# A change to a kernel

A Trainium2 kernel in raw Bass. Each change is traced through the code before it is run; then its result is given, and at the end why.

## The inputs

From the reference program:

~~~python
D_MODEL = 1024
BATCH = 1
SEQ = 256
DEPTH = 2
EPS = 1e-6
GLA_HEADS = 4
GLA_DK = 128
GLA_DV = 256
GLA_GATE_RANK = 16
GLA_GATE_TAU = 16.0
GLA_CHUNK = 64
GLA_PROJ = GLA_HEADS * (2 * GLA_DK + 2 * GLA_DV) + GLA_GATE_RANK
SWA_HEADS = 16
SWA_KV_HEADS = 4
SWA_GROUP = SWA_HEADS // SWA_KV_HEADS
SWA_HEAD_DIM = 64
SWA_WINDOW = 128
SWA_BLOCK = 128
ROT_DIM = SWA_HEAD_DIM // 4
ROPE_THETA = 500000.0
PEER_HEADS = 8
PEER_N_KEYS = 128
PEER_EXPERTS = PEER_N_KEYS * PEER_N_KEYS
PEER_TOPK = 16
PEER_QDIM = 256
PEER_BLOCK = 128
DEPTH_2 = 1
RET_HEADS = 4
RET_DK = 256
RET_DV = 256
RET_CHUNK = 128
MLA_HEADS = 8
MLA_NOPE = 128
MLA_ROPE = 64
MLA_V = 128
MLA_Q_LORA = 384
MLA_KV_LORA = 256
ATTN_BLOCK = 128
ROPE_THETA_2 = 10000.0
N_GROUPS = 4
EXPERTS_PER_GROUP = 8
TOP_K = 2
D_EXPERT = 256
RET_QK_W = RET_HEADS * RET_DK
RET_V_W = RET_HEADS * RET_DV
MLA_V_W = MLA_HEADS * MLA_V
IN_W = sum(SPLITS)
_drawn_inputs = setup_inputs
def setup_inputs(seed=0):
    out = dict(first_inputs(seed))
    for name, value in second_inputs(seed + 1).items():
        if name != "x":
            out[name + "_2"] = value
    return out
def setup_inputs(seed=0):
    import zlib
    import numpy as np
    out = dict(_drawn_inputs(seed))
    spreads = {}
    factors = {'norm_g': 3.077,
     'gla_b_g2': 3.75,
     'gla_norm_g': 5.56,
     'kv_mod_b': 4.792,
     'kv_norm_g': 8.0,
     'swa_sinks': 6.986,
     'norm1_2': 7.397,
     'norm2_2': 4.484,
     'q_norm_2': 8.0,
     'kv_norm_2': 8.0,
     'b_grp_2': 8.0,
     'b_exp_2': 6.089,
     'final_norm_2': 2.844}
    for name, (base, spread) in spreads.items():
        noise = np.random.default_rng([zlib.crc32(name.encode()), seed]).standard_normal(out[name].shape)
        drawn = base * np.exp(spread * noise) if base else spread * noise
        out[name] = __import__('jax').numpy.asarray(drawn.astype(out[name].dtype))
    for name, factor in factors.items():
        out[name] = (out[name] * factor).astype(out[name].dtype)
    return out
~~~

## The kernel

This version passes the check below. Parts that the changes do not touch are left out, as marked.

~~~python
from contextlib import ExitStack
import numpy as np
import concourse.bass as bass
from concourse import mybir
F32 = mybir.dt.float32
F32R = mybir.dt.float32r
I32 = mybir.dt.int32
U32 = mybir.dt.uint32
ALU = mybir.AluOpType
ACT = mybir.ActivationFunctionType
AX = mybir.AxisListType
P = 128
D = 1024
T = 256
DC = D // P
TT = T // P
EPS = 1e-6
GH, GDV, GC = 4, 256, 64
# ... lines 19 to 21 left out
PH, NK, TOPK = 8, 128, 16
# ... lines 23 to 25 left out
NG, EG = 4, 8
NE = NG * EG
HG = 4
NEG = -1.0e30
LOW = -3.0e38
RING = 4
# ... lines 32 to 39 stand in the diff
V_FIRST = 16
N_V = NK
V_ROWS = 3 * NK // 2
# ... lines 43 to 45 left out
MODS_GLA = (16, 56)
MODS_DOWN = ((56, 88), (104, 136))
# ... lines 48 to 50 left out
SPLIT = [(name, k) for name, first, last in
# ... lines 52 to 85 left out
SO, _ = offsets(STREAM)
MO, N_MAIN = offsets([(name, FIRST_MODS if name == "mod" else n) for name, n in STREAM
# ... lines 88 to 97 left out
def shape_constants():
# ... lines 99 to 103 left out
    c["iota"] = np.tile(r, (P, 1))
# ... lines 105 to 148 left out
def block_program(nc, stream, vecs, xin, pos, wg2, subk, consts, consts_g, consts_s, consts2, out):
    ctx = ExitStack()
    with ctx:
        def sb(name, shape, dt=F32):
            return ctx.enter_context(nc.sbuf_tensor(name, shape, dt))
        ring = [sb(f"ring{i}", [P, CH]) for i in range(RING)]
        xT = sb("xT", [P, DC, T])
        hT = sb("hT", [P, DC, T])
        modv = sb("modv", [P, 160])
        gain = sb("gain", [P, 7, 8])
        vec = sb("vec", [P, NV])
        cst = sb("cst", [P, NCST])
# ... lines 161 to 166 stand in the diff
        h_parts = sb("h_parts", [P, 2, DC, T], F32R)
        w_parts = [sb(f"w_parts{i}", [P, 2, CH // 2], F32R) for i in range(HALVES)]
        hot1 = hT[:, :, :].rearrange("p s (k n) -> p (s k) n", k=2)
        hot2 = h_parts[:, 0, :, :].rearrange("p s (k n) -> p (s k) n", k=2)
        a_parts = sb("a_parts", [P, 2, 2, T], F32R)
# ... lines 172 to 178 left out
        bank = [ctx.enter_context(nc.psum_tensor(f"bank{i}", [P, 512], F32)) for i in range(8)]
        root = bank[6][:, T:2 * T]
        def V(name):
            return vec[:, VO[name][0]:VO[name][1]]
        def C(name):
            return cst[:, CO[name][0]:CO[name][1]]
        ident, ones, iota = C("ident"), C("ones"), C("iota")
        one_col = C("cols")[:, 4:5]
        eps_col = C("cols")[:, 6:7]
# ... lines 188 to 198 left out
        def sem(name):
            if name not in sems:
                sems[name] = ctx.enter_context(nc.semaphore(name))
            return sems[name]
        counts = {}
        def signal(name):
            counts[name] = counts.get(name, 0) + 1
# ... lines 206 to 213 stand in the diff
        def squared(u, c):
            return DC * NORMS.index(u) + c + 1
        def results(u, c=DC - 1):
            return DC * RESULTS.index(u) + c + 1
        def scaled(u, c):
            return DC * SCALED.index(u) + c + 1
# ... lines 220 to 227 left out
        def tile_of(name):
            return bank[tile_no[name] % 4]
        def full_sem(name):
            return full[tile_no[name] % 4]
        def filled(name):
            return tile_no[name] // 4 + 1
        def free_sem(name):
            return free[tile_no[name] % 4]
        def freed(name):
            return tile_no[name] // 4 + 2
        class Bag:
            pass
        G, R, A, S, M, E, B, G2 = (Bag() for _ in range(8))
        G2.r2 = None
        ph = Place(8 * CH)
        G.gl = ph(T)
        G.wg2 = ph(4 * P)
        G.cst = ph(NCG)
        G.q = ph(GH * T).rearrange("p (h t) -> p h t", h=GH)
        G.k = ph(GH * T).rearrange("p (h t) -> p h t", h=GH)
        G.kd = ph(GH * T).rearrange("p (h t) -> p h t", h=GH)
        G.z = ph(GH * T).rearrange("p (h t) -> p h t", h=GH)
        G.b = ph(GH * T).rearrange("p (h t) -> p h t", h=GH)
        G.e = ph(GH * T).rearrange("p (h t) -> p h t", h=GH)
        G.e2 = ph(GH * T).rearrange("p (h t) -> p h t", h=GH)
        G.dec = ph(GH * NCH).rearrange("p (h n) -> p h n", h=GH)
        G.v = ph(2 * D).rearrange("p (a n) -> p a n", a=2)
        G.kt = ph(GH * T).rearrange("p (h b k) -> p h b k", h=GH, b=2)
        G.sm = ph(GH * T).rearrange("p (h t) -> p h t", h=GH)
        G.st = ph(GH * 2 * GDV).rearrange("p (h s e) -> p h s e", h=GH, s=2)
        G.sq = ph(4 * T).rearrange("p (h e t) -> p h e t", h=2, e=2)
        G.r = ph(GH * T).rearrange("p (h t) -> p h t", h=GH)
        G.og = ph(8 * T).rearrange("p (c t) -> p c t", c=8)
        G.o = ph(8 * T).rearrange("p (c t) -> p c t", c=8)
        ph = Place(ROUTE_TILE * T)
        R.subk = ph(2 * NK).rearrange("p (f n) -> p f n", f=2)
        R.q = ph(16 * T).rearrange("p (j t) -> p j t", j=16)
        R.s = ph(TT * 16 * NK).rearrange("p (a g n) -> p a g n", a=2, g=16)
        R.s2 = ph(16 * NK).rearrange("p (g n) -> p g n", g=16)
        R.v = ph(TT * 256).rearrange("p (a g k) -> p a g k", a=2, g=16)
        R.ix = ph(TT * 256).rearrange("p (a g k) -> p a g k", a=2, g=16)
        R.ixf = ph(TT * 256).rearrange("p (a g k) -> p a g k", a=2, g=16)
        R.cand = R.q[:, 0:8, :]
        R.cand2 = R.q[:, 8:16, :]
        R.cs = ph(128).rearrange("p (h k) -> p h k", h=PH)
        R.ci = ph(128).rearrange("p (h k) -> p h k", h=PH)
        R.ca = ph(128)
        R.cb = ph(128)
        R.caf = ph(128)
        R.cbf = ph(128)
        R.sum = ph(16)
        R.pick = ph(TT * 3 * 128).rearrange("p (a k n) -> p a k n", a=2, k=3)
        W = arena[:, 0:NK * T].rearrange("p (i t) -> p i t", i=NK)
        B.y = arena[:, 0:4 * 512].rearrange("p (a n) -> p a n", a=4)
# ... lines 282 to 297 left out
        M.cst = ph(NC2)
        M.perm = M.cst[:, C2O["perm_m"][0]:C2O["perm_m"][1]]
        M.q = ph(8 * T).rearrange("p (c t) -> p c t", c=8)
        M.k = ph(8 * T).rearrange("p (c t) -> p c t", c=8)
        M.v = ph(TT * D).rearrange("p (a n) -> p a n", a=2)
        M.g = ph(8 * T).rearrange("p (c t) -> p c t", c=8)
        M.gr = ph(8 * T).rearrange("p (c t) -> p c t", c=8)
        M.gm = ph(8 * T).rearrange("p (c t) -> p c t", c=8)
        M.cq = ph(3 * T).rearrange("p (c t) -> p c t", c=3)
        M.ckv = ph(2 * T).rearrange("p (c t) -> p c t", c=2)
        M.kp = ph(3 * T).rearrange("p (c t) -> p c t", c=3)
        M.sqc = ph(3 * T).rearrange("p (c t) -> p c t", c=3)
        M.sqk = ph(2 * T).rearrange("p (c t) -> p c t", c=2)
        M.s = ph(RH * 384).rearrange("p (h t) -> p h t", h=RH)
        M.sq = A.p[:, 0:6, :].rearrange("p h k -> p (h k)")[:, 0:8 * T].rearrange("p (c t) -> p c t", c=8)
        G2.r2 = ph(T)
        M.r = ph(RH * T).rearrange("p (h t) -> p h t", h=RH)
        M.y = ph(8 * T).rearrange("p (c t) -> p c t", c=8)
        M.t = A.p[:, 10:16, :].rearrange("p h k -> p (h k)")[:, 0:8 * T].rearrange("p (c t) -> p c t", c=8)
        M.sq2 = M.g
        M.qn, M.kn, M.vm = M.q, M.k, M.v
        M.qp = M.s[:, 0:3, :].rearrange("p h t -> p (h t)")[:, 0:4 * T].rearrange("p (c t) -> p c t", c=4)
        M.mg = M.g
# ... lines 321 to 352 left out
        def v_used(sp, n, c, it=0):
# ... lines 354 to 389 left out
        def _(sp):
# ... lines 391 to 424 left out
            def v_loads(l):
                n, base, seg = f"p{l}", SO[f"peer{l}_v"][0], MODS_DOWN[l]
# ... lines 427 to 468 left out
            kv = after_v[0] + RING
# ... lines 470 to 506 left out
                mm.then_inc(sem("square_sum"), 1)
        def project_norm(pe, name, src, tile, u, made=None, between={}):
# ... lines 509 to 607 left out
        def mods_pe(pe, seg, g):
            parts = mod_parts(seg)
            pe.wait_ge(sem("mod_made"), mod_number(8 * g + 8))
            t = open_tile(f"mods{g}")
            pe.wait_ge(free_sem(f"mods{g}"), freed(f"mods{g}") - 1)
            for i in range(8):
                part = parts[(8 * g + i - seg[0]) % len(parts)]
                column(pe, t[:, i:i + 1], part).then_inc(sem("mod_column"), 1)
            column(pe, t[:, 8:9], ones).then_inc(full_sem(f"mods{g}"), 1)
# ... lines 617 to 637 left out
        def gla_pe(pe):
# ... lines 639 to 691 left out
            for h in range(GH):
                pe.wait_ge(sem("g_sq"), h + 1)
                t = open_tile(f"g_ss{h}")
                pe.wait_ge(free_sem(f"g_ss{h}"), freed(f"g_ss{h}") - 1)
                for e in range(2):
                    mm = pe.matmul(t[:, 0:T], ones, G.sq[:, h % 2, e, :], start=(e == 0), stop=(e == 1))
                mm.then_inc(full_sem(f"g_ss{h}"), 1)
            for g in (3, 4):
                mods_pe(pe, MODS_GLA, g)
            project_norm(pe, "gla_out", G.o, "g_out", "0b", lambda q: (sem("g_y"), q // 2 + 1))
# ... lines 702 to 712 stand in the diff
                        pe.wait_ge(free_sem(f"{n}_q15"), freed(f"{n}_q15"))
                    t = open_tile(f"{n}_s{a}{h}")
                    pe.wait_ge(free_sem(f"{n}_s{a}{h}"), freed(f"{n}_s{a}{h}") - 1)
                    for half in range(2):
# ... lines 717 to 725 stand in the diff
                for k in range(3):
                    mm = pe.transpose(bank[4 + a][:, k * P:(k + 1) * P], R.pick[:, a, k, :], ident)
                mm.then_inc(sem(f"{n}_turned"), 1)
            up_pe(pe, l, ROUTE_TILE, NK)
            pe.sem_inc(sem(f"{n}_hot_free"), GROUPS)
            pe.sem_inc(sem(f"{n}_table_free"), GROUPS)
            pe.sem_inc(sem(f"{n}_parts_free"), HALVES)
# ... lines 733 to 741 stand in the diff
                        mm = pe.matmul(bank[4 + k][:, (s % 4) * P:(s % 4 + 1) * P], hot2[:, s, :].bitcast(F32),
                                       hot1[:, s, :], start=True, stop=True)
                    mm.then_inc(sem(f"{n}_hot_free"), 1)
            pe.wait_ge(sem(f"{n}_table_free"), GROUPS + T // 4)
            pe.wait_ge(sem(f"{n}_hot_free"), GROUPS + T // 4)
            pe.sem_inc(sem(f"{n}_parts_free"), DHALVES - HALVES)
# ... lines 748 to 754 stand in the diff
                for k in range(4):
                    for j in range(2):
                        half = 2 * k + j
                        pe.wait_ge(sem(f"{n}_low"), it * 8 + (half + 1))
                        w = w_parts[half % HALVES]
# ... lines 760 to 767 left out
                        mm.then_inc(sem(f"{n}_half_free"), 1)
        def down_pe(pe, l):
# ... lines 770 to 775 left out
            with pe.Fori(0, NK // 16) as it:
                for k in range(16):
                    for e in range(2):
                        half = 2 * k + e
                        pe.wait_ge(sem(f"{n}_low"), it * 32 + (2 * NK + half + 1))
# ... lines 781 to 788 left out
                    if k % 4 == 3:
                        m = k // 4
                        pe.wait_ge(sem("mod_made"), it * 4 + (mod_number(MODS_DOWN[l][0]) + m + 1))
                        column(pe, bank[0][:, bass.ds(it * 4 + m, 1)], mod_parts(MODS_DOWN[l])[m]).then_inc(sem("mod_column"), 1)
# ... lines 793 to 800 stand in the diff
                    mm = pe.transpose(t[:, a * P:(a + 1) * P], B.y[:, 2 * a + c // 4, (c % 4) * P:(c % 4 + 1) * P],
                                      ident)
                mm.then_inc(full_sem(f"{n}_y{c}"), 1)
                if c >= 2:
                    square_sum_pe(pe, u, c - 2)
            for c in (DC - 2, DC - 1):
                square_sum_pe(pe, u, c)
        def scores_pe(pe, n, heads, scores):
            for h in range(heads):
                t = open_tile(f"{n}_s{h}")
                pe.wait_ge(free_sem(f"{n}_s{h}"), freed(f"{n}_s{h}") - 1)
                mm = scores(h, t)
                mm.then_inc(full_sem(f"{n}_s{h}"), 1)
# ... lines 814 to 981 left out
        def moe_pe(pe):
# ... lines 983 to 1017 left out
            def down(k, step, hidden, summed):
                pe.wait_ge(sem("e_hlow"), hidden)
                for f in range(2):
                    for e in range(2):
                        half = 2 * (k + f) + e
                        pe.wait_ge(sem("e_low"), step(half + 1))
                        if f == 0:
                            pe.wait_ge(sem("e_summed"), summed + 2 * (e + 1))
# ... lines 1026 to 1042 left out
                    down(k + 4, step, it * 4 + (2 + j), it * 16 + 4 * (j + 1))
            for e in (30, 31):
                up(e % 2, 6 * e - 2, same)
# ... lines 1046 to 1052 stand in the diff
            gla_pe(pe)
            peer_pe(pe, 0)
            swa_pe(pe)
# ... lines 1056 to 1062 stand in the diff
                act.activation(hT[:, c, :], xT[:, c, :], ACT.Square).then_inc(sem("norm_squares"), 1)
                if u == "mid":
                    act.activation(M.sq2[:, c, :], xT[:, c, :], ACT.Square, scale=V("fing")[:, c:c + 1])\
                       .then_inc(sem("mid_squares"), 1)
        def split_high(act, name, k, j):
            half = split_half(name, k, j)
            act.wait_ge(landed_sem(name, k), landed_at(name, k))
            if half >= HALVES:
                act.wait_ge(sem("x_passed"), half - HALVES + 2)
            act.activation(split_parts(name, k, j)[:, 0, :], slot(name, k)[:, j * 512:(j + 1) * 512], ACT.Copy).then_inc(sem("x_high"), 1)
        def evict_split(act, work):
            for i, (_, evict) in enumerate(work):
                high = work[i + 2][0] if i + 2 < len(work) and work[i + 2][0] in SPLIT else None
# ... lines 1076 to 1087 left out
        def root_act(act, u, r):
            if u in MEANS:
                n = r.shape[1] if len(r.shape) == 3 else 1
                act.wait_ge(sem("norm_mean"), MEANS.index(u) + 1)
                act.activation(r, mean[:, 0, :] if n == 1 else mean[:, 0:n, :], ACT.Ln).then_inc(signal("norm_ln"), 1)
            else:
                act.wait_ge(sem("square_sum"), NORMS.index(u) + 1)
                act.activation(r, bank[7][:, 0:T], ACT.Ln, scale=1.0 / D, bias=eps_col).then_inc(signal("norm_ln"), 1)
            act.wait_ge(sem("norm_ln"), signalled("norm_ln"))
            act.activation(r, r, ACT.Exp, scale=-0.5).then_inc(sem("norm_root"), 1)
# ... lines 1098 to 1100 left out
                act.wait_ge(sem("norm_scaled"), scaled(u, c))
                act.activation(dst[:, c, :], dst[:, c, :], ACT.Identity, bias=shifts[:, c:c + 1]).then_inc(sem("norm_result"), 1)
        def copy_act(act, dst, name, src=None, func=ACT.Copy):
            act.wait_ge(full_sem(name), filled(name))
            t = tile_of(name)
            act.activation(dst, t[:, 0:T] if src is None else src(t), func).then_inc(free_sem(name), 1)
            act.wait_ge(free_sem(name), freed(name))
        def mod_act(act):
            act.activation(cact[:, 0:8], V("c"), ACT.Sigmoid).then_inc(signal("csig"), 1)
            act.wait_ge(sem("csig"), signalled("csig"))
            act.activation(cact[:, 8:16], V("c2"), ACT.Sigmoid).then_inc(signal("csig"), 1)
# ... lines 1112 to 1118 left out
        def gla_act(act):
# ... lines 1120 to 1125 left out
            act.activation(G.e, G.e, ACT.Sigmoid, scale=-1.0).then_inc(signal("g_act"), 1)
            act.wait_ge(sem("g_act"), signalled("g_act"))
            act.activation(G.e, G.e, ACT.Ln).then_inc(signal("g_ln"), 1)
            act.wait_ge(sem("g_ln"), signalled("g_ln"))
            for nh in range(2):
                for a in range(TT):
                    copy_act(act, G.v[:, a, nh * 512:(nh + 1) * 512], f"g_v{nh}{a}", lambda t: t[:, :])
            for c in range(8):
# ... lines 1134 to 1139 stand in the diff
                    act.wait_ge(full_sem(f"g_ss{h - 2}"), filled(f"g_ss{h - 2}"))
# ... lines 1141 to 1154 stand in the diff
                act.wait_ge(landed[slot_], landing)
                for j in range(2):
                    half = 2 * i_k + j
                    act.wait_ge(sem(f"{n}_half_free"), count + (j + 1))
                    act.activation(w_parts[half % HALVES][:, 0, :], ring[slot_][:, j * 512:(j + 1) * 512],
                                   ACT.Copy).then_inc(sem(f"{n}_high"), 1)
            def gelu(i, k, count):
                act.wait_ge(sem(f"{n}_half_free"), HALVES + count)
# ... lines 1163 to 1170 stand in the diff
                with act.Fori(first // 8, last // 8) as it:
                    for k in range(8):
                        gelu(bass.ds(it * 8 + k, 1), k % 4, it * 16 + 2 * (k + 1))
                        high((k + 3) % 8, it * 16 + 2 * (k + 3), it * 32 + tile_at(k + 3), base)
            for i in range(NK - 8, NK):
# ... lines 1176 to 1179 left out
            for it in range(T // TURN):
                for i, k in enumerate(SCALED_G):
                    act.wait_ge(sem(f"{n}_diff"), it * GROUPS + (k + 1))
                    part = hot1[:, 4 * k:4 * k + 4, :]
                    act.activation(part, part, ACT.Abs).then_inc(sem(f"{n}_abs"), 1)
                    act.wait_ge(sem(f"{n}_abs"), it * len(SCALED_G) + (i + 1))
                    for s in range(4 * k, 4 * k + 4):
                        tok = slice(it * TURN + s, it * TURN + s + 1)
# ... lines 1188 to 1193 stand in the diff
                for j in range(2):
                    half = 2 * k + j
                    act.wait_ge(sem(f"{n}_parts_free"), it * 32 + (half + 1))
                    act.activation(d_parts[half % DHALVES][:, 0, :], v_slot(l, c)[:, j * 512:(j + 1) * 512],
                                   ACT.Copy).then_inc(sem(f"{n}_high"), 1)
                if k == 0:
                    act.wait_ge(sem(f"{n}_table_free"), GROUPS + T // 4)
# ... lines 1201 to 1206 left out
            with act.Fori(0, NK // 16 - 1) as it:
                for k in range(16, 32):
                    down_high(k, it)
# ... lines 1210 to 1216 stand in the diff
            for g in range(heads // HG):
                act.wait_ge(sem(f"{n}_max"), g + 1)
                gs = slice(g * HG, (g + 1) * HG)
                if sinks:
                    act.activation(A.m[:, :, gs], A.m[:, :, gs], ACT.Exp).then_inc(signal("w_sink"), 1)
# ... lines 1222 to 1228 left out
        def attention_copies_act(act, n, heads, outp):
            def out(h):
                act.wait_ge(full_sem(f"{n}_o{h}"), filled(f"{n}_o{h}"))
                outp(h, tile_of(f"{n}_o{h}")).then_inc(free_sem(f"{n}_o{h}"), 1)
                act.wait_ge(free_sem(f"{n}_o{h}"), freed(f"{n}_o{h}"))
            for h in range(heads):
                if h >= 2:
                    act.wait_ge(full_sem(f"{n}_o{h - 2}"), filled(f"{n}_o{h - 2}"))
# ... lines 1237 to 1259 left out
                    act.wait_ge(sem("norm_mean"), MEANS.index(u) + 1)
                    act.activation(r, mean[:, i, :], ACT.Ln).then_inc(signal("norm_ln"), 1)
            def roots():
                act.wait_ge(sem("norm_ln"), signalled("norm_ln"))
                for r in (rs[:, :], G2.r2):
                    act.activation(r, r, ACT.Exp, scale=-0.5).then_inc(sem("norm_root"), 1)
# ... lines 1266 to 1347 left out
        def _(act):
# ... lines 1349 to 1369 left out
            shift_act(act, "kv", mod(48))
            swa_act(act)
            squares_act(act, "1b", "w_out")
            root_act(act, "1b", rs[:, :])
            act.dma_start(R.subk, subk[:, 2:4, :]).then_inc(sem("p1_subk"), 16)
# ... lines 1375 to 1382 stand in the diff
            squares_act(act, "2b", "mix")
            root_act(act, "2b", rs[:, :])
# ... lines 1385 to 1387 left out
            root_act(act, "out", rs[:, :])
        def mean_dve(dve, i, total, width, done, count):
            dve.tensor_scalar(mean[:, i, :], total, 1.0 / width, EPS, ALU.mult, ALU.add).then_inc(done, 1)
            dve.wait_ge(done, count)
        def root_dve(dve, u, r, t, n=1, out=None, m=None):
            if m is None:
                m = mean[:, 0, :] if n == 1 else mean[:, 0:n, :]
            dve.wait_ge(sem("norm_root"), ROOTS.index(u) + 1)
            dve.tensor_tensor(t, r, r, ALU.mult).then_inc(signal("dve_step"), 1)
            dve.wait_ge(sem("dve_step"), signalled("dve_step"))
            dve.scalar_tensor_tensor(t, t, -0.5, m, ALU.mult, ALU.mult).then_inc(signal("dve_step"), 1)
            dve.wait_ge(sem("dve_step"), signalled("dve_step"))
            dve.scalar_tensor_tensor(r if out is None else out, t, 1.5, r, ALU.add, ALU.mult).then_inc(signal("dve_step"), 1)
            dve.wait_ge(sem("dve_step"), signalled("dve_step"))
        def inv_root_dve(dve, u, r, t, tiles, width):
            for i, tile in enumerate(tiles):
                dve.wait_ge(full_sem(tile), filled(tile))
                mean_dve(dve, i, tile_of(tile)[:, 0:T], width, free_sem(tile), freed(tile))
            dve.sem_inc(sem("norm_mean"), 1)
            root_dve(dve, u, r, t, len(tiles))
        def norm_root_dve(dve, u):
            dve.wait_ge(sem("norm_ln"), ROOTS.index(u) + 1)
            mean_dve(dve, 0, bank[7][:, 0:T], D, signal("dve_step"), signalled("dve_step"))
            root_dve(dve, u, rs[:, :], hT[:, DC - 1, :], out=None if u == "mid" else root)
        def scale_dve(dve, gains, name, dst=None):
            dst = hT if dst is None else dst
            for c in range(DC):
# ... lines 1415 to 1435 stand in the diff
                cs = slice(4 * j, 4 * j + 4)
                dve.wait_ge(sem("norm_result"), results(u, 4 * j + 3))
                dve.tensor_copy(h_parts[:, 0, cs, :], src[:, cs, :]).then_inc(signal("dve_step"), 1)
                dve.wait_ge(sem("dve_step"), signalled("dve_step"))
                dve.tensor_tensor(h_parts[:, 1, cs, :], src[:, cs, :], h_parts[:, 0, cs, :].bitcast(F32),
                                  ALU.subtract).then_inc(sem(f"{n}_hparts"), 1)
        def split_lows(dve, name, k):
            for j in range(2):
                w = split_parts(name, k, j)
                dve.wait_ge(sem("x_high"), split_half(name, k, j) + 1)
                dve.tensor_tensor(w[:, 1, :], slot(name, k)[:, j * 512:(j + 1) * 512], w[:, 0, :].bitcast(F32),
                                  ALU.subtract).then_inc(sem("x_low"), 1)
        def update_dve(dve, tile, gate, chunks=range(DC)):
            for c in chunks:
                dve.wait_ge(full_sem(f"{tile}{c}"), filled(f"{tile}{c}"))
                t = tile_of(f"{tile}{c}")
                dve.scalar_tensor_tensor(xT[:, c, :], t[:, 0:T], gate[:, c:c + 1], xT[:, c, :],
                                                      ALU.mult, ALU.add).then_inc(free_sem(f"{tile}{c}"), 1)
                dve.wait_ge(free_sem(f"{tile}{c}"), freed(f"{tile}{c}"))
        def wrap(dve, r, tmp):
            for op, lim, step in ((ALU.is_gt, PI_IN, -TWO_PI), (ALU.is_lt, -PI_IN, TWO_PI)):
                dve.tensor_scalar(tmp, r, lim, step, op, ALU.mult).then_inc(signal("dve_step"), 1)
                dve.wait_ge(sem("dve_step"), signalled("dve_step"))
                dve.tensor_tensor(r, r, tmp, ALU.add).then_inc(signal("dve_step"), 1)
                dve.wait_ge(sem("dve_step"), signalled("dve_step"))
            dve.tensor_scalar(r, r, PI_IN, -PI_IN, ALU.min, ALU.max).then_inc(signal("dve_step"), 1)
            dve.wait_ge(sem("dve_step"), signalled("dve_step"))
# ... lines 1463 to 1477 left out
                    dve.tensor_tensor(buf[:, 0:w], buf[:, 0:w], buf[:, w:2 * w], ALU.add).then_inc(signal("dve_step"), 1)
# ... lines 1479 to 1544 left out
        def gla_dve(dve):
# ... lines 1546 to 1589 left out
            for n in range(NCH - 1):
                for h in range(GH):
                    dve.wait_ge(full_sem(f"g_u{n}{h}"), filled(f"g_u{n}{h}"))
# ... lines 1593 to 1601 left out
                    dve.sem_inc(sem("g_state"), 1)
            dve.wait_ge(sem("dve_step"), signalled("dve_step"))
            for h in range(GH):
                dve.wait_ge(sem("g_sq"), h + 1)
# ... lines 1606 to 1615 stand in the diff
            update_dve(dve, "g_out", mod(16))
        def peer_dve(dve, l):
            n = f"p{l}"
            iota16 = bank[7][:, 0:TOPK]
            values_p = bank[7][:, TOPK:TOPK + 256].rearrange("p (g k) -> p g k", g=16)
# ... lines 1621 to 1626 left out
            dve.tensor_copy(iota16, iota[:, 0:TOPK]).then_inc(signal("dve_step"), 1)
            dve.wait_ge(sem("dve_step"), signalled("dve_step"))
            for a in range(TT):
                v, ix, ixf = R.v[:, a], R.ix[:, a].bitcast(U32), R.ixf[:, a]
                for g in range(16):
                    if g % 2 == 0:
                        dve.wait_ge(free_sem(f"{n}_s{a}{g // 2}"), freed(f"{n}_s{a}{g // 2}"))
# ... lines 1634 to 1720 left out
                dve.tensor_tensor(w3, w3,
                                            R.sum[:, 8:16].unsqueeze(2).broadcast_to([P, PH, TOPK]), ALU.mult).then_inc(signal(f"{n}_picked"), 1)
                dve.wait_ge(sem(f"{n}_picked"), signalled(f"{n}_picked"))
            for a in range(TT):
                dve.wait_ge(sem(f"{n}_turned"), a + 1)
                dve.tensor_copy(route[:, :, a * P:(a + 1) * P],
                                bank[4 + a][:, 0:384].rearrange("p (k t) -> p k t", k=3)).then_inc(sem(f"{n}_route"), 1)
            dve.wait_ge(sem(f"{n}_route"), TT)
            dve.tensor_scalar(mean[:, 3, :], route[:, 2, :], -1.0, None, ALU.mult).then_inc(sem(f"{n}_negated"), 1)
            dve.wait_ge(sem(f"{n}_gelu"), NK)
            def apply_tables(it, k):
                dve.wait_ge(sem(f"{n}_hot_free"), it * GROUPS + (GROUPS + k + 1))
                part = W[:, :, bass.ds(it * TURN + 4 * k, 4)]
                dve.tensor_tensor(part, part, bank[4 + k][:, :].rearrange("p (t i) -> p i t", t=4),
                                  ALU.mult).then_inc(sem(f"{n}_table_free"), 1)
            iota_p, gates_p = bank[0][:, 0:P], bank[0][:, P:P + T]
            dve.tensor_copy(iota_p, iota)
            dve.tensor_copy(gates_p, route[:, 2, :]).then_inc(signal("dve_step"), 1)
            dve.wait_ge(sem("dve_step"), signalled("dve_step"))
            def ones2(it, k):
                dve.wait_ge(sem(f"{n}_hot_free"), it * GROUPS + (k + 1))
# ... lines 1742 to 1765 stand in the diff
                    dve.wait_ge(sem(f"{n}_high"), it * 32 + (2 * NK + half + 1))
                    w = d_parts[half % DHALVES]
                    dve.tensor_tensor(w[:, 1, :], v_slot(l, k)[:, j * 512:(j + 1) * 512],
                                      w[:, 0, :].bitcast(F32), ALU.subtract).then_inc(sem(f"{n}_low"), 1)
                dve.wait_ge(sem(f"{n}_ahigh"), it * 16 + (k + 1))
                dve.tensor_tensor(a_parts[:, k % 2, 1, :], W[:, bass.ds(it * 16 + k, 1), :].rearrange("p i t -> p (i t)"),
                                  a_parts[:, k % 2, 0, :].bitcast(F32), ALU.subtract).then_inc(sem(f"{n}_gated"), 1)
            for k in range(16):
                down_low(k)
            with dve.Fori(0, NK // 16 - 1) as it:
# ... lines 1776 to 1785 stand in the diff
                gs = slice(g * HG, (g + 1) * HG)
                for h in range(g * HG, (g + 1) * HG):
                    dve.wait_ge(full_sem(f"{n}_s{h}"), filled(f"{n}_s{h}"))
                    t = tile_of(f"{n}_s{h}")
                    dve.scalar_tensor_tensor(A.p[:, h, :], t[:, 0:384], scale, mask, ALU.mult, ALU.add)\
                       .then_inc(free_sem(f"{n}_s{h}"), 1)
                dve.wait_ge(free_sem(f"{n}_s{h}"), freed(f"{n}_s{h}"))
# ... lines 1793 to 1795 left out
                if sinks is not None:
# ... lines 1797 to 1801 left out
                    dve.tensor_tensor(A.m[:, :, gs], sk, A.m[:, :, gs], ALU.subtract).then_inc(sem(f"{n}_max"), 1)
# ... lines 1803 to 1858 left out
        def mix_dve(dve):
# ... lines 1860 to 1863 left out
            def rotation(name, x):
# ... lines 1865 to 1867 left out
                def ready():
# ... lines 1869 to 2076 left out
        def peer_pool(pool, l):
            n, base = f"p{l}", MO[f"peer{l}_u"][0]
            with pool.Fori(0, NK // 4) as it:
                for k in range(4):
                    for j in range(2):
# ... lines 2082 to 2084 left out
                        pool.tensor_tensor(w[:, 1, :], ring[(base + k) % RING][:, j * 512:(j + 1) * 512],
                                           w[:, 0, :].bitcast(F32), ALU.subtract).then_inc(sem(f"{n}_low"), 1)
            pool.wait_ge(sem(f"{n}_route"), TT)
            with pool.Fori(0, T // TURN) as it:
                for k in range(GROUPS):
                    pool.wait_ge(sem(f"{n}_hot_free"), it * GROUPS + (k + 1))
# ... lines 2091 to 2096 stand in the diff
            c_b = cact[:, 0:8].unsqueeze(2).broadcast_to([P, DC, P])
            c2_b = cact[:, 8:16].unsqueeze(2).broadcast_to([P, DC, P])
            for lo, hi, c in ((0, 2, c_b), (2, 8, c2_b if l else c_b)):
# ... lines 2100 to 2103 left out
        def moe_pool(pool):
            for k in range(4):
                for j in range(2):
# ... lines 2107 to 2109 left out
                    pool.tensor_tensor(w[:, 1, :], ring[moe_slot(k)[0]][:, j * 512:(j + 1) * 512],
                                       w[:, 0, :].bitcast(F32), ALU.subtract).then_inc(sem("e_first_low"), 1)
            pool.wait_ge(sem("norm_result"), results("2b"))
            pool.memset(B.y, 0.0).then_inc(sem("e_zeroed"), 1)
            mods_pool(pool, MODS_MOE, 1)
        def mod_pool(pool, seg, i, j, c_b, it=None):
            buf, part = mod_buffers(seg)[j % 2], mod_parts(seg)[i % len(mod_parts(seg))]
# ... lines 2117 to 2182 left out
def layout(x):
    S = {}
# ... lines 2185 to 2236 left out
    V = {"mod_b": cols(x["mod_b"][0], x["kv_mod_b"], x["mod_b"][1], x["b_ada_2"]), "ng0a": cols(x["norm_g"][0, 0]),
# ... lines 2238 to 2264 left out
~~~

## The check

Each version is built for the chip and then run in the instruction-level simulator with its race detector on. The run must end, and the outputs must be finite and agree with the reference within bounds. A version can fail by a data race, a semaphore race, a deadlock, NaN or inf, wrong values, a read of memory that it has not written, or a refusal by the build. The simulator fills memory that was never written with NaN and refuses most reads of bytes that still belong to an earlier tile. The race detector takes semaphore waits and drains, with what follows from them, as order. Queue order serves between TensorE's matmuls and transposes, except in the row-tile case below; on another engine it does not order a compute instruction's write after an earlier compute instruction's read, whatever the distance. It also counts as data races, when nothing orders them, two engines on one PSUM bank and 32-partition quadrant, reads included; two matmuls from different row tiles of one tiling mode into one bank and quadrant; and two Pool instructions in which different Q7 cores both read or both write the same 16 partitions, the cores being counted from each operand's start partition. A wait on an engine's compute instruction covers its earlier compute instructions. Most reads of SBUF or PSUM bytes last written under another tensor's name are refused, padding included.

## Change 1, to the kernel above

~~~diff
--- before.py
+++ after.py
@@ -32,8 +32,9 @@
 HALVES = 4
 TURN = 16
 GROUPS = TURN // 4
-SCALED_G = (0, 2, 3)
-PICKED_G = 1
+SCALED_G = (0, 2)
+PICKED_G = (1, 3)
+RELU_G = 3
 CH = 1024
 DHALVES = 8
 DRING = 8
@@ -161,6 +162,7 @@
         rope_c = sb("rope_c", [P, T])
         rope_s = sb("rope_s", [P, T])
         cact = sb("cact", [P, 16])
+        warm = sb("warm", [P, 1])
         rs = sb("rs", [P, T])
         mean = sb("mean", [P, 4, T])
         route = mean[:, 0:3, :]
@@ -206,8 +208,8 @@
             return sem(name)
         def signalled(name):
             return counts[name]
-        ROOTS = ["0a", "g", "0b", "kv", "1b", "mid", "2a", "cq", "ckv", "r", "2b", "out"]
-        MEANS = ["g", "2a", "cq", "ckv", "r"]
+        ROOTS = ["0a", "g0", "g1", "0b", "kv", "1b", "2a", "mid", "cq", "ckv", "r", "2b", "out"]
+        MEANS = ["g0", "g1", "mid", "2a", "cq", "ckv", "r"]
         NORMS = ["0a", "0b", "kv", "1b", "mid", "2b", "out"]
         RESULTS = ["0a", "0b", "kv", "1a", "1b", "2a", "2b", "out"]
         SCALED = ["0a", "0b", "kv", "1a", "1b", "2a", "2b"]
@@ -702,11 +704,12 @@
         def peer_pe(pe, l):
             n = f"p{l}"
             project_all(pe, f"peer{l}_q", 16, hT, f"{n}_q", f"{l}b", f"{n}_hparts")
-            if l == 0:
-                for g in (5, 6):
-                    mods_pe(pe, MODS_GLA, g)
+            pe.sem_inc(sem(f"{n}_half_free"), HALVES)
             pe.wait_ge(sem(f"{n}_subk"), 16)
             for a in range(TT):
+                if l == 0 and a == 1:
+                    for g in (5, 6):
+                        mods_pe(pe, MODS_GLA, g)
                 for h in range(PH):
                     pe.wait_ge(free_sem(f"{n}_q{2 * h + 1}"), freed(f"{n}_q{2 * h + 1}"))
                     if h == 0:
@@ -717,9 +720,8 @@
                         mm = pe.matmul(t[:, half * NK:(half + 1) * NK], R.q[:, 2 * h + half, a * P:(a + 1) * P],
                                        R.subk[:, half, :], start=True, stop=True)
                     mm.then_inc(full_sem(f"{n}_s{a}{h}"), 1)
-            if l == 0:
-                pe.wait_ge(free_sem("mods6"), freed("mods6"))
-            pe.sem_inc(sem(f"{n}_half_free"), HALVES)
+            for h in range(PH - 4, PH):
+                pe.wait_ge(free_sem(f"{n}_s{TT - 1}{h}"), freed(f"{n}_s{TT - 1}{h}"))
             up_pe(pe, l, 0, ROUTE_TILE)
             pe.wait_ge(sem(f"{n}_picked"), TT)
             for a in range(TT):
@@ -733,9 +735,12 @@
             with pe.Fori(0, T // TURN) as it:
                 for k in range(GROUPS):
                     pe.wait_ge(sem(f"{n}_table_free"), it * GROUPS + (k + 1))
-                    pe.wait_ge(sem(f"{n}_hot2"), it * GROUPS + (k + 1))
-                    if k == PICKED_G:
-                        pe.wait_ge(sem(f"{n}_picked_hot"), it + 1)
+                    if k == RELU_G:
+                        pe.wait_ge(sem(f"{n}_relu_hot2"), it + 1)
+                    else:
+                        pe.wait_ge(sem(f"{n}_hot2"), it * (GROUPS - 1) + (k + 1))
+                    if k in PICKED_G:
+                        pe.wait_ge(sem(f"{n}_picked_hot"), it * len(PICKED_G) + (PICKED_G.index(k) + 1))
                     else:
                         pe.wait_ge(sem(f"{n}_scaled_hot"), it * len(SCALED_G) + (SCALED_G.index(k) + 1))
                     for s in range(4 * k, 4 * k + 4):
@@ -748,7 +753,8 @@
             pe.wait_ge(sem(f"{n}_gelu"), NK)
             down_pe(pe, l)
             pe.wait_ge(sem(f"{n}_mods"), 1)
-            back_pe(pe, n, "kv" if l == 0 else "mid", {0: (sem(f"{n}_ysb"), 4)})
+            act_y, dve_y = sem(f"{n}_ysb"), sem(f"{n}_ysb_dve")
+            back_pe(pe, n, "kv" if l == 0 else "mid", {0: ((act_y, 1), (dve_y, 1)), 2: ((act_y, 2), (dve_y, 2))})
         def up_pe(pe, l, first, last):
             n = f"p{l}"
             with pe.Fori(first // 4, last // 4) as it:
@@ -793,8 +799,8 @@
             column(pe, bank[0][:, 511:512], ones).then_inc(sem(f"{n}_sum"), 1)
         def back_pe(pe, n, u, ready):
             for c in range(DC):
-                if c in ready:
-                    pe.wait_ge(*ready[c])
+                for made in ready.get(c, ()):
+                    pe.wait_ge(*made)
                 t = open_tile(f"{n}_y{c}")
                 pe.wait_ge(free_sem(f"{n}_y{c}"), freed(f"{n}_y{c}") - 1)
                 for a in range(TT):
@@ -1046,7 +1052,7 @@
                 down(6 * e + 2, same, e, 4 * (e - 1))
             down(6 * NE - 2, same, NE, 4 * (NE - 1))
             mods_pe(pe, MODS_MOE, 19)
-            back_pe(pe, "e", "out", {0: (sem("e_summed"), 4 * NE + 2), 4: (sem("e_summed"), 4 * NE + 4)})
+            back_pe(pe, "e", "out", {0: ((sem("e_summed"), 4 * NE + 2),), 4: ((sem("e_summed"), 4 * NE + 4),)})
         @block.tensor
         def _(pe):
             mod_pe(pe)
@@ -1056,7 +1062,10 @@
             peer_pe(pe, 1)
             mix_pe(pe)
             moe_pe(pe)
+        def log_table(act):
+            act.activation(warm[:, :], eps_col, ACT.Ln)
         def squares_act(act, u, tile=None):
+            log_table(act)
             for c in range(DC):
                 if tile is not None:
                     act.wait_ge(free_sem(f"{tile}{c}"), freed(f"{tile}{c}"))
@@ -1134,6 +1143,7 @@
                 copy_act(act, G.og[:, c, :], f"g_og{c}", func=ACT.Silu)
             for h in range(GH):
                 copy_act(act, G.kt[:, h, :, :], f"g_kt{h}", lambda t: t[:, 0:T].rearrange("p (b k) -> p b k", b=2))
+            log_table(act)
             for h in range(GH):
                 act.wait_ge(sem("g_o"), h + 1)
                 if h >= 2:
@@ -1141,14 +1151,16 @@
                 act.activation(G.sq[:, h % 2, :, :], bank[4 + h][:, :].rearrange("p (e t) -> p e t", e=2),
                                          ACT.Square).then_inc(signal("g_sq"), 1)
                 act.wait_ge(sem("g_sq"), signalled("g_sq"))
-            root_act(act, "g", G.r)
+            pairs = [bank[4 + i][:, :].rearrange("p (h t) -> p h t", h=2) for i in range(2)]
+            for i, r in enumerate(pairs):
+                act.wait_ge(sem("norm_mean"), MEANS.index(f"g{i}") + 1)
+                act.activation(r, mean[:, 2 * i:2 * i + 2, :], ACT.Ln).then_inc(signal("norm_ln"), 1)
+            for i, r in enumerate(pairs):
+                act.wait_ge(sem("norm_ln"), signalled("norm_ln") - 1 + i)
+                act.activation(r, r, ACT.Exp, scale=-0.5).then_inc(sem("norm_root"), 1)
         def peer_act(act, l):
             n = f"p{l}"
             evict_split(act, evictions(act, f"peer{l}_q", f"{n}_q", lambda j: R.q[:, j, :], 16))
-            for a in range(TT):
-                for h in range(PH):
-                    copy_act(act, R.s[:, a, 2 * h:2 * h + 2, :], f"{n}_s{a}{h}",
-                             lambda t: t[:, 0:2 * NK].rearrange("p (g n) -> p g n", g=2))
             base = MO[f"peer{l}_u"][0]
             def high(i_k, count, landing, table):
                 slot_ = (table + i_k) % RING
@@ -1163,8 +1175,13 @@
                 act.activation(W[:, i, :], bank[k][:, 0:T], ACT.Gelu).then_inc(sem(f"{n}_gelu"), 1)
             def tile_at(i):
                 return 16 * ((base + i) // RING + 1)
-            for i in range(3):
-                high(i, 2 * i, tile_at(i), base)
+            for a in range(TT):
+                for h in range(PH):
+                    copy_act(act, R.s[:, a, 2 * h:2 * h + 2, :], f"{n}_s{a}{h}",
+                             lambda t: t[:, 0:2 * NK].rearrange("p (g n) -> p g n", g=2))
+                    if a == TT - 1 and h in (2, 5):
+                        high(h // 3, 2 * (h // 3), tile_at(h // 3), base)
+            high(2, 4, tile_at(2), base)
             for first, last in ((0, ROUTE_TILE), (ROUTE_TILE, NK - 8)):
                 if first:
                     act.wait_ge(sem(f"{n}_picked"), TT)
@@ -1188,6 +1205,11 @@
                         ins = act.activation(hot1[:, s, :], hot1[:, s, :], ACT.Relu, scale=mean[:, 3, tok],
                                              bias=route[:, 2, tok])
                     ins.then_inc(sem(f"{n}_scaled_hot"), 1)
+                act.wait_ge(sem(f"{n}_diff2"), it + 1)
+                part = hot2[:, 4 * RELU_G:4 * RELU_G + 4, :]
+                act.activation(part, part.bitcast(F32), ACT.Abs).then_inc(sem(f"{n}_abs2"), 1)
+                act.wait_ge(sem(f"{n}_abs2"), it + 1)
+                act.activation(part, part.bitcast(F32), ACT.Relu, scale=-1.0, bias=one_col).then_inc(sem(f"{n}_relu_hot2"), 1)
             def down_high(k, it=0):
                 c = k
                 act.wait_ge(v_landed(c), it * 32 + v_landed_at(l, c))
@@ -1210,7 +1232,7 @@
             back_act(act, n)
         def back_act(act, n):
             act.wait_ge(sem(f"{n}_sum"), 1)
-            for a in range(4):
+            for a in range(2):
                 act.activation(B.y[:, a, :], bank[4 + a][:, :], ACT.Copy).then_inc(signal(f"{n}_ysb"), 1)
                 act.wait_ge(sem(f"{n}_ysb"), signalled(f"{n}_ysb"))
         def attention_act(act, n, heads, sinks):
@@ -1375,8 +1397,12 @@
             shift_act(act, "1b", mod(88))
             peer_act(act, 1)
             squares_act(act, "mid", "p1_y")
-            root_act(act, "mid", rs[:, :])
-            root_act(act, "2a", M.r[:, 0, :])
+            for i, (u, r) in enumerate((("mid", rs[:, :]), ("2a", M.r[:, 0, :]))):
+                act.wait_ge(sem("norm_mean"), MEANS.index(u) + 1)
+                act.activation(r, mean[:, i, :], ACT.Ln).then_inc(signal("norm_ln"), 1)
+            act.wait_ge(sem("norm_ln"), signalled("norm_ln"))
+            for r in (M.r[:, 0, :], rs[:, :]):
+                act.activation(r, r, ACT.Exp, scale=-0.5).then_inc(sem("norm_root"), 1)
             act.dma_start(M.cst, consts2).then_inc(sem("loaded2"), 16)
             shift_act(act, "2a", mod(112))
             mix_act(act)
@@ -1415,21 +1441,20 @@
                 dve.scalar_tensor_tensor(dst[:, c, :], xT[:, c, :], gains[:, c:c + 1], root, ALU.mult, ALU.mult)\
                    .then_inc(sem(name), 1)
         def norm_mid_dve(dve):
-            norm_root_dve(dve, "mid")
-            r1, r2 = rs[:, :], M.r[:, 0, :]
-            dve.tensor_tensor(M.r[:, 1, :], r1, r1, ALU.mult).then_inc(signal("dve_step"), 1)
-            dve.wait_ge(sem("dve_step"), signalled("dve_step"))
-            dve.tensor_tensor(M.r[:, 1, :], bank[6][:, 0:T], M.r[:, 1, :], ALU.mult).then_inc(signal("dve_step"), 1)
-            dve.wait_ge(sem("dve_step"), signalled("dve_step"))
-            mean_dve(dve, 0, M.r[:, 1, :], D, signal("dve_step"), signalled("dve_step"))
-            dve.sem_inc(sem("norm_mean"), 1)
-            root_dve(dve, "2a", r2, hT[:, DC - 1, :])
+            fin, both, w = rs[:, :], M.r[:, 0, :], M.r[:, 1, :]
+            dve.wait_ge(sem("square_sum"), NORMS.index("mid") + 1)
+            mean_dve(dve, 0, bank[7][:, 0:T], D, sem("norm_mean"), MEANS.index("mid") + 1)
+            dve.tensor_scalar(w, mean[:, 0, :], EPS, None, ALU.mult).then_inc(signal("dve_step"), 1)
+            dve.wait_ge(sem("dve_step"), signalled("dve_step"))
+            dve.scalar_tensor_tensor(mean[:, 1, :], bank[6][:, 0:T], 1.0 / D, w, ALU.mult, ALU.add).then_inc(sem("norm_mean"), 1)
+            dve.wait_ge(sem("norm_mean"), MEANS.index("2a") + 1)
+            root_dve(dve, "2a", both, hT[:, DC - 1, :], out=root, m=mean[:, 1, :])
+            scale_dve(dve, gain[:, 5, :], "norm_scaled")
+            root_dve(dve, "mid", fin, w)
             for c in range(DC):
-                dve.scalar_tensor_tensor(xT[:, c, :], xT[:, c, :], V("fing")[:, c:c + 1], r1, ALU.mult, ALU.mult)\
+                dve.scalar_tensor_tensor(xT[:, c, :], xT[:, c, :], V("fing")[:, c:c + 1], fin, ALU.mult, ALU.mult)\
                    .then_inc(signal("dve_step"), 1)
-                dve.wait_ge(sem("dve_step"), signalled("dve_step"))
-                dve.scalar_tensor_tensor(hT[:, c, :], xT[:, c, :], gain[:, 5, c:c + 1], r2, ALU.mult, ALU.mult)\
-                   .then_inc(sem("norm_scaled"), 1)
+            dve.wait_ge(sem("dve_step"), signalled("dve_step"))
         def parts_dve(dve, n, u, src=None):
             src = hT if src is None else src
             for j in range(2):
@@ -1606,10 +1631,25 @@
                 ins = dve.tensor_tensor(G.o[:, 2 * h:2 * h + 2, :], bank[4 + h][:, :].rearrange("p (e t) -> p e t", e=2),
                                         G.og[:, 2 * h:2 * h + 2, :], ALU.mult)
             ins.then_inc(signal("dve_step"), 1)
-            inv_root_dve(dve, "g", G.r, G.e2, [f"g_ss{h}" for h in range(GH)], GDV)
             for h in range(GH):
-                dve.tensor_tensor(G.o[:, 2 * h:2 * h + 2, :], G.o[:, 2 * h:2 * h + 2, :],
-                                  G.r[:, h:h + 1, :].broadcast_to([P, 2, T]), ALU.mult).then_inc(signal("g_y"), 1)
+                tile = f"g_ss{h}"
+                dve.wait_ge(full_sem(tile), filled(tile))
+                mean_dve(dve, h, tile_of(tile)[:, 0:T], GDV, free_sem(tile), freed(tile))
+                if h % 2:
+                    dve.sem_inc(sem("norm_mean"), 1)
+            for i in range(2):
+                r = bank[4 + i][:, :].rearrange("p (h t) -> p h t", h=2)
+                t, m = G.e2[:, 2 * i:2 * i + 2, :], mean[:, 2 * i:2 * i + 2, :]
+                dve.wait_ge(sem("norm_root"), ROOTS.index(f"g{i}") + 1)
+                dve.tensor_tensor(t, r, m, ALU.mult).then_inc(signal("dve_step"), 1)
+                dve.wait_ge(sem("dve_step"), signalled("dve_step"))
+                dve.scalar_tensor_tensor(t, t, -0.5, r, ALU.mult, ALU.mult).then_inc(signal("dve_step"), 1)
+                dve.wait_ge(sem("dve_step"), signalled("dve_step"))
+                dve.scalar_tensor_tensor(r, t, 1.5, r, ALU.add, ALU.mult).then_inc(signal("dve_step"), 1)
+                dve.wait_ge(sem("dve_step"), signalled("dve_step"))
+                for h in (2 * i, 2 * i + 1):
+                    dve.tensor_tensor(G.o[:, 2 * h:2 * h + 2, :], G.o[:, 2 * h:2 * h + 2, :],
+                                      r[:, h % 2:h % 2 + 1, :].broadcast_to([P, 2, T]), ALU.mult).then_inc(signal("g_y"), 1)
             for g in (3, 4):
                 mods_dve(dve, g)
             gains_dve(dve, ((1, "ng0b", 32),))
@@ -1742,24 +1782,27 @@
                 dve.tensor_tensor(hot2[:, 4 * k:4 * k + 4, :], iota_p.unsqueeze(1).broadcast_to([P, 4, P]),
                                   route[:, 1, bass.ds(it * TURN + 4 * k, 4)].unsqueeze(2).broadcast_to([P, 4, P]),
                                   ALU.is_equal).then_inc(sem(f"{n}_hot2"), 1)
-            def picked(it):
-                k = PICKED_G
+            def picked(it, k):
                 dve.wait_ge(sem(f"{n}_diff"), it * GROUPS + (k + 1))
                 part = hot1[:, 4 * k:4 * k + 4, :]
                 dve.scalar_tensor_tensor(part, part, 0.0, gates_p[:, bass.ds(it * TURN + 4 * k, 4)].unsqueeze(2)
                                          .broadcast_to([P, 4, P]), ALU.is_equal, ALU.mult).then_inc(sem(f"{n}_picked_hot"), 1)
             for k in range(GROUPS):
-                ones2(0, k)
-                if k == PICKED_G + 1:
-                    picked(0)
+                if k != RELU_G:
+                    ones2(0, k)
+            picked(0, 1)
             with dve.Fori(0, T // TURN - 1) as it:
                 for k in range(GROUPS):
                     apply_tables(it, k)
-                    ones2(it + 1, k)
-                    if k == PICKED_G + 1:
-                        picked(it + 1)
+                    if k != RELU_G:
+                        ones2(it + 1, k)
+                    if k == 0:
+                        picked(it, 3)
+                picked(it + 1, 1)
             for k in range(GROUPS):
                 apply_tables(T // TURN - 1, k)
+                if k == 0:
+                    picked(T // TURN - 1, 3)
             def down_low(k, it=0):
                 for j in range(2):
                     half = 2 * k + j
@@ -1776,10 +1819,15 @@
                 for k in range(16, 32):
                     down_low(k, it)
             dve.wait_ge(sem(f"{n}_sum"), 1)
+            for a in (2, 3):
+                dve.tensor_copy(B.y[:, a, :], bank[4 + a][:, :]).then_inc(sem(f"{n}_ysb_dve"), 1)
             lo, hi = MODS_DOWN[l]
             dve.tensor_tensor(modv[:, lo:hi], bank[0][:, 0:hi - lo], V("mod_b")[:, lo:hi], ALU.add).then_inc(sem(f"{n}_mods"), 1)
             dve.wait_ge(sem(f"{n}_mods"), 1)
             gains_dve(dve, ((2, "ng1a", 72), (4, "kvg", 56)) if l == 0 else ((5, "n1", 120),))
+            if l:
+                dve.tensor_tensor(gain[:, 5, :], gain[:, 5, :], V("fing"), ALU.mult).then_inc(signal("dve_step"), 1)
+                dve.wait_ge(sem("dve_step"), signalled("dve_step"))
             update_dve(dve, f"{n}_y", mod(40 if l == 0 else 104))
         def softmax_dve(dve, n, heads, scale, mask, sinks):
             for g in range(heads // HG):
@@ -2091,6 +2139,10 @@
                     pool.tensor_tensor(hot1[:, 4 * k:4 * k + 4, :], iota.unsqueeze(1).broadcast_to([P, 4, P]),
                                        route[:, 0, bass.ds(it * TURN + 4 * k, 4)].unsqueeze(2).broadcast_to([P, 4, P]),
                                        ALU.subtract).then_inc(sem(f"{n}_diff"), 1)
+                pool.wait_ge(sem(f"{n}_gelu"), NK)
+                pool.tensor_tensor(hot2[:, 4 * RELU_G:4 * RELU_G + 4, :], iota.unsqueeze(1).broadcast_to([P, 4, P]),
+                                   route[:, 1, bass.ds(it * TURN + 4 * RELU_G, 4)].unsqueeze(2).broadcast_to([P, 4, P]),
+                                   ALU.subtract).then_inc(sem(f"{n}_diff2"), 1)
             pool.wait_ge(sem(f"{n}_hot_free"), GROUPS + T // 4)
             seg = MODS_DOWN[l]
             first, j0 = (0, 2)[l], mod_number(seg[0])
~~~

### Trace

1. Hunks in order.
 - Constants: `SCALED_G = (0, 2)`, `PICKED_G = (1, 3)`, `RELU_G = 3`.
 - A new `warm` tensor, [P, 1].
 - `ROOTS`: "g" becomes g0, g1, and 2a now precedes mid. `MEANS` gains g0, g1, mid.
 - `peer_pe`: `half_free` is released before the scores, mods 5 and 6 move to a == 1, and a wait on the last four score tiles is added.
 - Table loop on PE: new waits `relu_hot2`, `hot2` at 3 per trip, `picked_hot` at 2 per trip.
 - `back_pe`: tuples of waits. B.y is made half by ACT, half by DVE.
 - ACT: `log_table`, GLA roots in banks 4 and 5, `high(0)` and `high(1)` among the score copies, Abs/Relu on hot2 group 3, mid/2a roots.
 - DVE: `norm_mid_dve`, GLA root, `picked(it, k)`, copies from banks 6 and 7, `gain[:, 5]` times fing.
 - Pool: `diff2` into hot2 group 3.

2. Norm counters. `norm_mean` gets 1 and 2 from `if h % 2: dve.sem_inc`, then 3 (`mean_dve` with `done` = norm_mean) and 4 (`scalar_tensor_tensor(mean[:, 1, :]`). `MEANS` indices give g0=1, g1=2, mid=3, 2a=4, and cq, ckv, r = 5 to 7. `norm_root`: 0a=1, g0=2, g1=3, 0b=4, kv=5, 1b=6, 2a=7, mid=8. ACT's Exp order is `(M.r[:, 0, :], rs[:, :])`, which is 2a then mid. `norm_ln` for 0b is 4, which is `ROOTS.index+1`. All agree.

3. GLA root in PSUM. Can ACT's `Ln` into bank 4 meet DVE's `G.o` multiply reading bank 4+h? `norm_mean` 1 is sent after DVE waited for `freed("g_ss1")`, its own later instruction, which covers all four multiplies. ACT's own squares were waited through `g_sq`. While DVE refines bank 4, ACT may run Exp on bank 5: different banks. The g_ss tiles lie in banks 0 to 3. Second Exp waits `signalled - 1 + 1` = 3, the first waits 2; one engine increments.

4. GLA arithmetic and operands. t = r·m, t = -0.5·t·r, r = (t+1.5)·r: the same Newton step. Each DVE instruction has one PSUM input (r) and one SBUF input, within the Trainium skill's limit of one PSUM tensor input; outputs are 4-byte. `mean` rows 0 to 3 are all written before `norm_root` 2, and `G.e2` is written after that wait. PE's projection waits `g_y`, after the last read of banks 4 and 5. Closed.

5. `half_free` released early. The Trainium skill says a sequencer increment waits only for dispatch, so project_all's matmuls may still be reading `w_parts`. Does ACT write `w_parts[0]` too soon? `high(0)` comes after `copy_act` of s12, which waits `full_sem` of a PE matmul issued after project_all; matmuls complete in program order. Closed by that wait. Counts: `high(0)` asks 1, 2; `high(1)` asks 3, 4; the release is 4. `high(2)` asks 5, 6, which up_pe supplies after ACT's last copy.

6. Banks 0 to 3 at up_pe. With `high` ahead of the last copies, `low` no longer proves the tiles empty. The new loop `for h in range(PH - 4, PH)` waits for s14 to s17, four consecutive tiles, hence all four banks. Mods5 and mods6 sit two tiles before s12 in one rotation: with s00 = b, mods5 = b+8, s12 = b+12, so s12 opened only after mods5 was freed, and s13 after mods6. That replaces the removed wait on mods6.

7. Deadlock over mods? s12 needs DVE to free mods5. In the old order mods5 shared a bank with s02, so DVE must already free it before it waits for s02; its text there is left out but unchanged. The new mods5 needs s04 freed, by ACT, whose copies of a = 0 wait for no DVE step. PE then issues mods5 and DVE proceeds. PE now waits `{n}_subk` before the mods; who issues the layer 0 load is left out, while layer 1's is on ACT with no mods involved. `high(0)` waits for a landing whose loading lines are also left out; mods6 has been computed by then.

8. Table loop, trip 0. Pool writes hot1 groups 0 to 3, then waits gelu NK and writes hot2[12:16]. DVE `ones2` for 0, 1, 2 gives `hot2` 1, 2, 3. `picked(0, 1)` gives 1. PE group 0: hot2≥1, scaled≥1. Group 1: hot2≥2, picked≥1. Group 2: hot2≥3, scaled≥2. Group 3: relu_hot2≥1, picked≥2. `picked(0, 3)` follows `apply_tables(0, 0)`, which needs only PE group 0. No cycle.

9. Trip 7: hot2 22 to 24, picked 15 and 16, scaled 15 and 16, relu 8. DVE by then has issued 3·8 ones and picks (7,1), (7,3). Trip 15: the loop of 15 ends with `picked(15, 1)`; the tail gives `picked(15, 3)` as number 32 after `apply_tables(15, 0)`. PE asks 31 and 32. Matches.

10. Reuse of hot2 group 3. Pool's write at trip it follows its wait `hot_free ≥ it*4+4`, PE's group 3 of trip it-1. At it = 0 gelu NK covers the up matmuls that could read `h_parts`. ACT waits `diff2`, Abs, waits `abs2`, Relu with scale -1 and bias 1: 1 - |d| clipped, one at d = 0 and zero otherwise on integers. The in-place operands are bitcast to F32 on read. All Pool operands start at partition 0.

11. B.y. c<4 reads rows 0 and 2, c≥4 rows 1 and 3. Waits at c=0 are ACT 1 and DVE 1, which are rows 0 and 2; at c=2 both 2. square_sum into bank 7 starts at c=2, after DVE's copy of bank 7. DVE writes B.y after `{n}_sum`, past the down matmuls. Moe's `ready` is rewrapped with the same numbers.

12. norm_mid. both = 1/sqrt(bank6/D + EPS·m) equals r1·r2, and `gain[:, 5]` now carries fing. DVE reads bank 6 after square_sum; the old read had only that order too, through ACT. `w` is rewritten by root_dve after the `norm_mean` 4 wait. xT is overwritten after scale_dve read it; the dve_step waits inside `root_dve(dve, "mid", ...)` are on later DVE instructions and cover those reads. hT[DC-1] as scratch is finished before the scaling writes it.

13. `log_table`. `warm` is only written; each pair of writes has ACT waits between (g_sq, norm_ln). It reads `eps_col` from `cst`. On the first norm this is earlier than root_act's read, which was behind square_sum. Whether ACT has waited for the constants by then is in left-out lines (mod_act's remainder and the start of the ACT block), so it stays open but no printed line shows a fault.

14. Forecast. Every counter, bank and overwrite that is printed closes. The riskiest new access is Pool's write of hot2 group 3, closed by the k = 3 wait on `hot_free` and the gelu wait. Remaining doubt is the early read of `eps_col` (a race or unwritten read) and the hidden landings. A pass is the expected result.

Verdict before the run: it passes the check (chance of passing: 77 in 100).

### Result

The version passed the check. It also gave the right result on a Trainium2 chip.

## Why change 1 passed

A near version deadlocked:

~~~text
DeadlockException: Deadlock detected!
simulate(): machine quiescent with 21 timeline(s) still parked — deadlock:
  core 0 I-13667: parked on SemWait { wait: SyncWait { sync_type: semaphore, id: 216, ant_name: Some("p0_high"), wait_mode: sem_ge_reg, wait_value: None, wait_reg: Some("Pool_tmp_13664") }, receive_overhead_ns: 35 }
  core 0 I-15064: parked on SemWait { wait: SyncWait { sync_type: semaphore, id: 111, ant_name: Some("bank_free2"), wait_mode: sem_ge_imm, wait_value: Some(25), wait_reg: None }, receive_overhead_ns: 7 }
[cut]
~~~

From that version to this one:

~~~diff
--- before.py
+++ after.py
@@ -1180,7 +1180,7 @@
                     copy_act(act, R.s[:, a, 2 * h:2 * h + 2, :], f"{n}_s{a}{h}",
                              lambda t: t[:, 0:2 * NK].rearrange("p (g n) -> p g n", g=2))
-                    if a == TT - 1 and h in (1, 3, 5):
-                        i = h // 2
-                        high(i, 2 * i, tile_at(i), base)
+                    if a == TT - 1 and h in (2, 5):
+                        high(h // 3, 2 * (h // 3), tile_at(h // 3), base)
+            high(2, 4, tile_at(2), base)
             for first, last in ((0, ROUTE_TILE), (ROUTE_TILE, NK - 8)):
                 if first:
~~~

The easiest place to break is the moved `high` calls. `pe.sem_inc(sem(f"{n}_half_free"), HALVES)` supplies only 4, and further increments come from `up_pe`. In `high`, `act.wait_ge(sem(f"{n}_half_free"), count + (j + 1))` asks 1, 2 for `high(0)`, 3, 4 for `high(1)`, and 5, 6 for `high(2)`. PE reaches `up_pe` only after `pe.wait_ge(free_sem(f"{n}_s{TT - 1}{h}"), ...)` for h = 4 to 7, which ACT's copies satisfy. `high(2, 4, tile_at(2), base)` after both copy loops keeps that circle open.

The near version ran `high(2, 4, ...)` at h = 5, before the copies of h = 6 and 7. ACT then waits for 5 from a PE that waits for those two tiles. The message fits: Pool is parked on `p0_high`, the next high part never arriving, and another instruction on `bank_free2` at 25, the wait on the tile of h = 7, likely by DVE. The message does not name the engine of that second instruction. The deciding rule, no wait may depend on a later instruction of its own queue through another engine, comes from the code's counts.

The trace in hindsight. Step 5 decided it: `high(2)` asks 5, 6, "which up_pe supplies after ACT's last copy". It did not follow what an earlier call would do, and step 14 ranked Pool's hot2 write as riskiest instead. One false count: step 6 says mods5 and mods6 "sit two tiles before s12"; with s00 = b they are b+8 and b+9, four and three before b+12. Its bank sharing still holds. Steps 7 and 13 rested partly on left-out lines: the landings, the `{n}_subk` load and the early `eps_col` read. The pass settles those for the simulator, and the chip run gave the right result.

To carry over. When work that draws on a semaphore's initial release is moved among copies that its supplier waits for, count the release against each moved call's demand; a call that exceeds it must follow the last of those copies.
